# A change to a kernel

A Trainium2 kernel in Tile. Each change is traced through the code before it is run; then its result is given, and at the end why.

## The inputs

From the reference program:

~~~python
D_MODEL = 1024
BATCH = 1
SEQ = 2048
DEPTH = 1
DEC_BATCH = 8
DEC_SEQ = 4
PAST_LEN = 2048
PAGE_SIZE = 128
N_META = 16
ATTN_WIDTH = D_MODEL // 2
SSM_WIDTH = D_MODEL - ATTN_WIDTH
N_HEADS = 4
QK_DIM = 64
HEAD_DIM = 2 * QK_DIM
SSM_GROUP = 16
N_SSM_GROUPS = SSM_WIDTH // SSM_GROUP
SSM_STATE = 64
D_FF = 2816
CONV_WIDTH = 3
Q_BLOCK = 128
EPS = 1e-6
NEG = -1e30
PROJ_WIDTH = 3 * N_HEADS * HEAD_DIM + SSM_WIDTH
kernel_name = "hymba_s5_diffattn_convffn_step"
_first_inputs = setup_inputs
_narrow_inputs = setup_inputs
~~~

The reference program's inputs, by name, type and shape:

~~~text
x_prompt: float32 [1, 2048, 1024]
x_sample: float32 [8, 4, 1024]
cache_k: float32 [1, 160, 128, 4, 128]
cache_v: float32 [1, 160, 128, 4, 128]
state_ssm_re: float32 [1, 8, 32, 64]
state_ssm_im: float32 [1, 8, 32, 64]
state_ffn_conv: float32 [1, 8, 2, 2816]
page_table: int32 [8, 16]
meta_tokens: float32 [16, 1024]
norm1: float32 [1, 1024]
w_in: float32 [1, 1024, 2048]
q_norm: float32 [1, 2, 64]
k_norm: float32 [1, 2, 64]
lam_q: float32 [1, 2, 64]
lam_k: float32 [1, 2, 64]
sub_norm: float32 [1, 128]
ssm_a_re: float32 [1, 32, 64]
ssm_a_im: float32 [1, 32, 64]
ssm_log_dt: float32 [1, 32]
ssm_b_re: float32 [1, 32, 64, 16]
ssm_b_im: float32 [1, 32, 64, 16]
ssm_c_re: float32 [1, 32, 16, 64]
ssm_c_im: float32 [1, 32, 16, 64]
ssm_d: float32 [1, 32, 16]
w_glu: float32 [1, 512, 512]
b_glu: float32 [1, 512]
w_out: float32 [1, 1024, 1024]
norm2: float32 [1, 1024]
w_gate: float32 [1, 1024, 2816]
w_up: float32 [1, 1024, 2816]
ffn_conv_w: float32 [1, 3, 2816]
ffn_conv_b: float32 [1, 2816]
w_down: float32 [1, 2816, 1024]
~~~

## The kernel

This version passes the check below. Parts that the changes do not touch are left out, as marked.

~~~python
import math
from contextlib import ExitStack
import numpy as np
import concourse.bass as bass
import concourse.tile as tile
from concourse import mybir
from concourse.masks import make_identity
F32 = mybir.dt.float32
F32R = mybir.dt.float32r
BF16 = mybir.dt.bfloat16
I32 = mybir.dt.int32
AF = mybir.ActivationFunctionType
ALU = mybir.AluOpType
AX = mybir.AxisListType
PSUM = bass.MemoryType.PSUM
DRAM = bass.MemoryType.DRAM
P = 128
D = 1024
KT = D // P
NM = 16
TP = 2064
NS = 8
TS = 4
T = TP + NS * TS
NT = 17
H = 4
DFF = 2816
FT = DFF // P
G = 32
GC = 16
NST = 64
CH = 8
NJ = TP // CH
NPG = 16
EPS = 1e-6
NEG = -1e30
NU = NJ + 2 * NS
NC = NJ + NS
# ... lines 39 to 44 stand in the diff
class Step:
    def __init__(self, tc, ins, outs):
        self.tc, self.nc, self.i, self.o = tc, tc.nc, ins, outs
    def split(self, hi, lo, src):
        nc = self.nc
        nc.scalar.activation(hi, src, AF.Copy)
        nc.vector.tensor_tensor(out=lo, in0=src, in1=hi.bitcast(F32), op=ALU.subtract)
    def split_scaled(self, hi, lo, src, g):
        nc = self.nc
        nc.scalar.activation(hi, src, AF.Copy, scale=g)
        nc.vector.scalar_tensor_tensor(out=lo, in0=src, scalar=g, in1=hi.bitcast(F32), op0=ALU.mult, op1=ALU.subtract)
    def mm3(self, out, lh, ll, rh, rl, start, stop):
        mm = self.nc.tensor.matmul
        mm(out, lhsT=lh, rhs=rh, start=start, stop=False)
        mm(out, lhsT=lh, rhs=rl, start=False, stop=False)
        mm(out, lhsT=ll, rhs=rh, start=False, stop=stop)
    def rsqrt(self, pool, ss, shape, scale, eps, tag):
        nc = self.nc
        v = pool.tile(shape, F32, name="rs_v", tag=tag + "v")
        y = pool.tile(shape, F32, name="rs_y", tag=tag + "y")
        t = pool.tile(shape, F32, name="rs_t", tag=tag + "t")
        nc.vector.tensor_scalar(out=v, in0=ss, scalar1=scale, scalar2=eps, op0=ALU.mult, op1=ALU.add)
        nc.scalar.activation(t, v, AF.Sqrt)
        nc.vector.reciprocal(y, t)
        nc.vector.tensor_tensor(out=t, in0=y, in1=y, op=ALU.mult)
        nc.vector.tensor_tensor(out=t, in0=t, in1=v, op=ALU.mult)
# ... lines 71 to 77 stand in the diff
        self.identB = cp.tile([P, P], BF16, name="identB")
# ... lines 79 to 90 stand in the diff
        l2 = cp.tile([P, 2], F32, name="l2")
        nc.vector.tensor_reduce(out=l2, in_=lq, axis=AX.X, op=ALU.add)
        le = cp.tile([P, 2], F32, name="le")
        nc.scalar.activation(le, l2, AF.Exp)
        self.nlam = cp.tile([P, 1], F32, name="nlam")
        nc.vector.tensor_tensor(out=self.nlam, in0=le[:, 1:2], in1=le[:, 0:1], op=ALU.subtract)
        nc.vector.tensor_scalar(out=self.nlam, in0=self.nlam, scalar1=-LAM_INIT, scalar2=None, op0=ALU.add)
        self.qTs = cp.tile([P, H, 48], F32, name="qTs")
        self.kTs = cp.tile([P, H, 48], F32, name="kTs")
# ... lines 100 to 106 stand in the diff
        self.OT = dp.tile([H, P, T], F32, name="OT")
        self.RR = dp.tile([H, RRW], F32, name="RR")
        self.TBL = dp.tile([3, G, NST, NJ], F32, name="TBL")
        self.GT = dp.tile([CH, 512, NC], F32, name="GT")
        self.ST = dp.tile([2, 4, P, T], F32, name="ST")
        self.X1 = dp.tile([T, D], F32, name="X1")
        self.XN2 = dp.tile([2, KT, P, T], F32, name="XN2")
# ... lines 114 to 123 left out
    def normed_T(self, pools, xt, n, g, hi, lo):
        nc = self.nc
        wp, pp = pools
        xs = wp.tile([P, D], F32, name="xs", tag="xs")
        ss = wp.tile([P, 1], F32, name="ss", tag="ss")
        nc.scalar.activation(xs[:n], xt[:n], AF.Square, accum_out=ss[:n])
        r = self.rsqrt(wp, ss[:n], [n, 1], 1.0 / D, EPS, "xr")
        if g is None:
            nc.vector.tensor_scalar(out=xs[:n], in0=xt[:n], scalar1=r, scalar2=None, op0=ALU.mult)
        else:
            nc.vector.scalar_tensor_tensor(out=xs[:n], in0=xt[:n], scalar=r, in1=g[:n], op0=ALU.mult, op1=ALU.mult)
        for b in range(2):
            tp = pp.tile([P, 4, P], F32, name="tp", tag="ps")
            for k in range(4):
                kk = 4 * b + k
                nc.tensor.transpose(tp[:, k, :n], xs[:n, kk * P : (kk + 1) * P], self.ident[:n, :n])
            self.split(hi[:, 4 * b : 4 * b + 4, :n], lo[:, 4 * b : 4 * b + 4, :n], tp[:, :, :n])
# ... lines 141 to 144 left out
        tp = pt.tile([P, 512], F32, name="tpg1", tag="ps")
# ... lines 146 to 150 left out
        for gt, nm, f in ((self.gq, "q_norm", 0.125), (self.gk, "k_norm", None)):
# ... lines 152 to 160 left out
            a = wq.tile([P, 512], F32R, name="wh", tag="wh")
            b = wq.tile([P, 512], F32R, name="wl", tag="wl")
# ... lines 163 to 174 left out
                xt = wu.tile([P, D], F32, name="xt", tag="xt", bufs=3)
# ... lines 176 to 208 left out
    def project_kvq(self, kept, xq, wp, wq, pm, pt):
        nc = self.nc
        held = None
        for z, q0 in enumerate((6, 0, 2, 4)):
# ... lines 213 to 221 left out
            for grp in ((0, 2, 1), (1, 2, 0))[z % 2]:
# ... lines 223 to 225 left out
                for x, at, t in xs:
                    n = rows_of(t)
                    c = slice(at, at + n)
                    pj = pm.tile([P, 512], F32, name="pj", tag="pj")
                    for k in range(KT):
                        self.mm3(pj[:n], x[:, 0, k, c], x[:, 1, k, c], ws[k][0], ws[k][1], k == 0, k == KT - 1)
                    (self.put_q, self.put_k, self.put_v)[grp](wp, pt, pj, t, n)
# ... lines 233 to 248 stand in the diff
    def heads_norm(self, wp, pj, n, g):
        nc = self.nc
        wk = wp.tile([P, 2, 512], F32, name="wk", tag="w4", bufs=3)
        sq, kn, kg = wk[:, 0], wk[:, 1], wk[:, 0]
        nc.scalar.activation(sq[:n], pj[:n], AF.Square)
        ss = wp.tile([P, 8], F32, name="hss", tag="hss")
        nc.vector.tensor_reduce(out=ss[:n], in_=sq[:n].rearrange("p (a d) -> p a d", d=64), axis=AX.X, op=ALU.add)
# ... lines 256 to 262 left out
    def heads_T(self, wp, pt, kg, n, keep):
        nc = self.nc
        tp = pt.tile([P, H, P], F32, name="tpk", tag="ps")
# ... lines 266 to 268 left out
        hi, lo = hl[:, 0], hl[:, 1]
# ... lines 270 to 273 left out
    def put_k(self, wp, pt, pj, t, n):
# ... lines 275 to 277 left out
        kp = o["k_prompt"][0, 0].rearrange("t h d -> t (h d)")
# ... lines 279 to 281 left out
        hi, lo = self.heads_T(wp, pt, kg, n, self.kTs)
# ... lines 283 to 287 left out
    def put_q(self, wp, pt, pj, t, n):
        nc = self.nc
        kg = self.heads_norm(wp, pj, n, self.gq)
        m = min(n, TP - t * P)
        hi, lo = self.heads_T(wp, pt, kg, n, self.qTs)
        for c in range(2):
            for s, x in enumerate((hi, lo)):
# ... lines 295 to 388 stand in the diff
                nc.tensor.matmul(dst, lhsT=qs[:, 1, c, qa : qa + M], rhs=kt[c][:, x:y], start=False, stop=not masked)
                if masked:
                    lo_ = max(diag, x)
# ... lines 392 to 455 stand in the diff
        NN = NS * TS
        W = NK + NN
        pt = cp.tile([P, NS], I32, name="pgt")
# ... lines 459 to 461 left out
        idx = cp.tile([P, 8, NS], I32, name="idx")
# ... lines 463 to 466 left out
        for nm in ("cache_k", "cache_v"):
# ... lines 468 to 470 left out
        sel = cp.tile([64, NS, 32], F32, name="sel")
        nc.sync.dma_start(out=sel, in_=i["c_sel"])
        nmask = cp.tile([P, 2, NN], F32, name="nmask")
        nc.sync.dma_start(out=nmask, in_=i["c_new"])
        c01 = cp.tile([P, 2], F32, name="c01")
        nc.sync.dma_start(out=c01, in_=i["c_comp"])
# ... lines 477 to 483 stand in the diff
        qhl = cp.tile([P, 2, H, NN], F32R, name="qhl")
        self.split(qhl[:, 0], qhl[:, 1], self.qTs[:, :, NM:])
        def gather(nm, s, r):
            kt = wp.tile([P, 2, 512], F32, name="kv", tag="kv", bufs=3)
            nc.gpsimd.indirect_dma_start(
                out=kt.rearrange("p t d -> p (t d)"), out_offset=None, in_=rows[nm],
                in_offset=bass.IndirectOffsetOnAxis(ap=idx[:, r, s : s + 1], axis=0))
            return kt
        for half in range(2):
            S = wp.tile([P, W], F32, name="Ss", tag="Ss", bufs=1)
            for pr in range(2):
# ... lines 495 to 497 left out
                for z in range(2):
                    for c in range(2):
                        for s in range(2):
                            dst = qbd[c * 64 : c * 64 + 64, s * 544 : s * 544 + 544].rearrange("p (h x) -> p h x", h=H)[
                                :, :, z * 64 + c * 4 : z * 64 + c * 4 + 4]
                            nc.gpsimd.tensor_copy(dst, qhl[c * 64 : c * 64 + 64, z, :, TS * (s0 + s) : TS * (s0 + s + 1)])
                for r in range(4):
                    Sp = pp.tile([P, 512], F32, name="Sp", tag="ps")
                    for s in range(2):
                        kk = [gather("cache_k", s0 + s, 2 * r + z) for z in range(2)]
                        for h in range(H):
                            tp = pp.tile([P, 4, P], F32, name="tps", tag="ps")
                            for t in range(4):
                                nc.tensor.transpose(tp[:, t], kk[t // 2][:, t % 2, h * P : (h + 1) * P], self.ident)
                            kT = wp.tile([P, 2, 4, P], F32R, name="kT", tag="hl", bufs=4)
                            self.split(kT[:, 0], kT[:, 1], tp)
                            j = s * 4 + h
                            q = qbd[:, j * P : j * P + P]
# ... lines 516 to 522 stand in the diff
            nc.gpsimd.memset(qn, 0.0)
            for s in range(4):
                for c in range(2):
                    dst = qn.rearrange("p (h x) -> p h x", h=H)[c * 64 : c * 64 + 64, :, s * 32 + c * 4 : s * 32 + c * 4 + 4]
                    tk = NM + TS * (half * 4 + s)
                    nc.gpsimd.tensor_copy(dst, self.qTs[c * 64 : c * 64 + 64, :, tk : tk + 4])
            Sn = pp.tile([P, 512], F32, name="Sn", tag="ps")
# ... lines 530 to 532 left out
            nm = wp.tile([P, 1], F32, name="snm", tag="snm")
            nc.vector.tensor_reduce(out=nm, in_=S, axis=AX.X, op=ALU.max, negate=True)
            sm = wp.tile([P, 1], F32, name="ssm", tag="ssm")
# ... lines 536 to 538 left out
            for s in range(4):
                sq = half * 4 + s
                if s % 2 == 0:
                    wT = wp.tile([P, 17, 2, 2, 32], F32R, name="swT", tag="swT", bufs=1)
                    rw = slice(32 * s, 32 * s + 64)
                    for r in range(5):
                        tp = pp.tile([P, 4, P], F32, name="tps2", tag="ps")
                        n, K = (4, P) if r < 4 else (1, NN)
                        for t in range(n):
                            c0 = r * 512 + t * P
# ... lines 549 to 553 left out
                def pv(kb, K, vh, vl):
                    l = wT[:K, kb, s % 2].rearrange("p z q -> p (z q)")
                    nc.tensor.matmul(os_, lhsT=l, rhs=vh, start=(kb == 0), stop=False)
                    nc.tensor.matmul(os_, lhsT=l, rhs=vl, start=False, stop=(kb == 16))
                for r in range(8):
                    vt = gather("cache_v", sq, r)
                    vh = wp.tile([P, 2, 512], F32R, name="vh", tag="hl", bufs=4)
                    nc.scalar.activation(vh, vt, AF.Copy)
                    vl = wp.tile([P, 2, 512], F32R, name="vl", tag="hl", bufs=4)
                    nc.gpsimd.tensor_tensor(out=vl, in0=vt, in1=vh.bitcast(F32), op=ALU.subtract)
# ... lines 564 to 570 stand in the diff
                if sq:
                    nc.vector.tensor_tensor(out=asum, in0=att, in1=asum, op=ALU.add)
# ... lines 573 to 579 stand in the diff
        r = self.rsqrt(wp, ss, [32, H], 1.0 / P, EPS, "sar")
        nc.vector.tensor_tensor(out=a.rearrange("p (h d) -> p h d", h=H), in0=a.rearrange("p (h d) -> p h d", h=H),
                                in1=r.unsqueeze(2).to_broadcast([32, H, P]), op=ALU.mult)
        tp = pp.tile([P, 4, P], F32, name="tps4", tag="ps")
        for h in range(H):
            nc.tensor.transpose(tp[:, h, :32], a[:, h * P : (h + 1) * P], self.ident[:32, :32])
# ... lines 586 to 599 left out
    def ssm_params(self, cp, wp, pp):
        nc, i = self.nc, self.i
        v = nc.vector
        def sm(name, shape=(P, G)):
# ... lines 604 to 623 left out
        nc.scalar.activation(rho, adr, AF.Exp, scale=float(CH))
# ... lines 625 to 729 left out
        tp = pp.tile([P, 512], F32, name="tpd", tag="ps")
# ... lines 731 to 759 left out
    def turns(self, cs, sn):
# ... lines 761 to 763 left out
        with tc.tile_pool(name="tbl", bufs=2, side="right", reuse_waits="tile") as wp:
# ... lines 765 to 794 left out
    def ssm_prepare(self, bk, wp, pp):
        nc = self.nc
        v, gp = nc.vector, nc.gpsimd
        NG = 4
# ... lines 799 to 829 left out
        tp = pp.tile([P, NG, P], F32, name="tpb", tag="ps")
        kp = pp.tile([P, NG, P], F32, name="kpp", tag="ps")
# ... lines 832 to 843 left out
    def ssm_states(self, bk, mats, wp, pp):
        nc = self.nc
        v, gp = nc.vector, nc.gpsimd
        NG = 4
# ... lines 848 to 873 left out
    def ssm_outputs(self, bk, mats, Hh, wp, pp):
        nc = self.nc
        NG = 4
# ... lines 877 to 895 left out
        tp = pp.tile([P, 512], F32, name="tpo2", tag="ps")
# ... lines 897 to 901 left out
    def glu(self, cp, wp, pp):
# ... lines 903 to 906 left out
        tp = pp.tile([P, 512], F32, name="tpbg", tag="ps")
        nc.tensor.transpose(tp[:, :4], bn, self.ident[:4, :4])
        nc.vector.tensor_copy(bg, tp[:, :4])
        wh = cp.tile([P, 4, 512], F32R, name="gwh")
        wl = cp.tile([P, 4, 512], F32R, name="gwl")
# ... lines 912 to 916 left out
        for ja, jb in jr:
# ... lines 918 to 923 left out
            for t0 in (0, 4):
# ... lines 925 to 930 left out
                for m in range(4):
# ... lines 932 to 942 left out
                    if w > nj:
                        hi, lo = [x[:, m, nj * CH : nj * CH + NS * TS].rearrange("p (s t) -> p t s", t=TS) for x in ghl]
                        self.split(hi, lo, sg[:, :, nj:w])
            c0, cn = CH * ja, nj * CH + ns * TS
            for s in range(2):
                nc.sync.dma_start(out=self.ST[s, :, :, c0 : c0 + cn].rearrange("m p t -> p m t"), in_=ghl[s][:, :, :cn].bitcast(F32))
    def load_w_out(self, k0, cp, wp, gain):
        nc, i = self.nc, self.i
        wh, wl = [], []
        for k in range(k0, k0 + H):
            raw = wp.tile([P, D], F32, name="oraw", tag="ot")
            nc.sync.dma_start(out=raw, in_=i["w_out"][0, k * P : (k + 1) * P])
            a = cp.tile([P, D], F32R, name="owh", tag=f"owh{k}")
            b = cp.tile([P, D], F32R, name="owl", tag=f"owl{k}")
            if gain is None:
                self.split(a, b, raw)
            else:
                self.split_scaled(a, b, raw, gain)
            wh.append(a)
            wl.append(b)
        return wh, wl
    def out_ssm(self, cp, wp, pm):
        nc = self.nc
        wh, wl = self.load_w_out(H, cp, wp, None)
        for t in range(NT):
            n = rows_of(t)
            tk = slice(t * P, t * P + n)
            a = wp.tile([P, 2, H, P], F32R, name="sa", tag="sa")
            for s in range(2):
                nc.sync.dma_start(out=a[:, s, :, :n].bitcast(F32), in_=self.ST[s, :, :, tk].rearrange("k p t -> p k t"))
            xt = wp.tile([P, D], F32, name="oxt", tag="oxt")
# ... lines 974 to 1004 stand in the diff
                for k in range(H):
                    self.mm3(po[:n], a[:, 0, k, :n], a[:, 1, k, :n], wh[k][:, c], wl[k][:, c], k == 0, k == H - 1)
                nc.vector.tensor_tensor(out=xt[:n, c], in0=po[:n], in1=xt[:n, c], op=ALU.add)
# ... lines 1008 to 1014 stand in the diff
        nc, i = self.nc, self.i
        self.cw = cw = cp.tile([P, FT, 4], F32, name="cw")
        self.hs = hs = cp.tile([P, FT, NS * 2], F32, name="hs")
# ... lines 1018 to 1033 left out
    def ffn(self, pools):
        nc, i, o = self.nc, self.i, self.o
        xp, wp, pg, pd, pt = pools
        cw, hs, carry = self.cw, self.hs, self.carry
        chunks = [range(f, f + 2) for f in range(0, FT, 2)]
        for blk in range(4):
            t0, t1 = 4 * blk, (4 * blk + 4 if blk < 3 else NT)
            c0 = t0 * P
            c1 = min(t1 * P, T)
            N = c1 - c0
# ... lines 1044 to 1088 left out
    def gate_up(self, f, blk, cols, xs, wp, pg, pt, cw, hs, carry):
        nc, i = self.nc, self.i
        ws = []
        for nm in ("w_gate", "w_up"):
# ... lines 1093 to 1100 left out
        for a, b in cols:
# ... lines 1102 to 1118 left out
            if last:
# ... lines 1120 to 1133 left out
                fs = slice(f * P, (f + 1) * P)
# ... lines 1135 to 1140 left out
    def run(self):
        tc = self.tc
        def pool(name, bufs, **kw):
            return tc.tile_pool(name=name, bufs=bufs, reuse_waits="tile", **kw)
        with ExitStack() as st:
# ... lines 1146 to 1152 stand in the diff
                    with ExitStack() as left:
                        e = left.enter_context
                        pm = e(pool("pjm", 4, space=PSUM))
# ... lines 1156 to 1170 left out
                        for bk in range(8):
                            if bk < 7:
                                mats.append(self.ssm_prepare(bk + 1, sw, pb))
                                Hh.append(self.ssm_states(bk + 1, mats[bk + 1], sw, pb))
                            self.ssm_outputs(bk, mats[bk], Hh[bk], sw, pb)
                        self.ssm_finish(sw, pb)
                        sst.close()
                        with pool("glc", 1, side="right") as gc, pool("glw", 2, side="right") as gw:
                            self.glu(gc, gw, pb)
# ... lines 1180 to 1204 stand in the diff
        "ssm_b_re", "ssm_b_im", "ssm_c_re", "ssm_c_im", "ssm_d", "w_glu", "b_glu", "w_out", "norm2", "w_gate", "w_up",
        "ffn_conv_w", "ffn_conv_b", "w_down"]
# ... lines 1207 to 1224 left out
    for half in range(2):
# ... lines 1226 to 1249 left out
~~~

## The check

Each version is built for the chip and then run in the instruction-level simulator with its race detector on. The run must end, and the outputs must be finite and agree with the reference within bounds. A version can fail by a data race, a semaphore race, a deadlock, NaN or inf, wrong values, a read of memory that it has not written, or a refusal by the build. The simulator fills memory that was never written with NaN and refuses most reads of bytes that still belong to an earlier tile. Tile gives a tile its slot at its first write; tiles of one tag take their slots in the order in which the code first writes them, while other ready work may be reordered; a deadlock over slots is found when the kernel is built.

## Change 1, to the kernel above

~~~diff
--- before.py
+++ after.py
@@ -39,6 +39,7 @@
 GROUPS = [(2 * a, 2 * a + 2) for a in range(7)] + [(14, NT)]
 XW = 2 * P + 48
 RRW = P * NT + NS * TS
+AHEAD = (1,1)
 LAM_INIT = 0.8 - 0.6 * math.exp(-0.3 * 0)
 def rows_of(t):
     return P if t < NT - 1 else T - P * (NT - 1)
@@ -71,7 +72,7 @@
         nc.vector.tensor_scalar(out=t, in0=t, scalar1=-0.5, scalar2=1.5, op0=ALU.mult, op1=ALU.add)
         nc.vector.tensor_tensor(out=y, in0=y, in1=t, op=ALU.mult)
         return y
-    def constants(self, cp):
+    def constants(self, cp, tp):
         nc, i = self.nc, self.i
         self.ident = cp.tile([P, P], F32, name="ident")
         make_identity(nc, self.ident)
@@ -79,12 +80,12 @@
         nc.vector.tensor_copy(self.identB, self.ident)
         self.ones = cp.tile([P, 32], F32, name="ones")
         nc.vector.memset(self.ones, 1.0)
-        cm = cp.tile([P, P], F32, name="cm")
+        cm = tp.tile([P, P], F32, name="cm")
         nc.sync.dma_start(out=cm, in_=i["c_causal"])
         self.maskB = cp.tile([P, P], BF16, name="maskB")
         nc.vector.tensor_copy(self.maskB, cm)
-        lq = cp.tile([P, 2, 64], F32, name="lq")
-        lk = cp.tile([P, 2, 64], F32, name="lk")
+        lq = tp.tile([P, 2, 64], F32, name="lq")
+        lk = tp.tile([P, 2, 64], F32, name="lk")
         nc.sync.dma_start(out=lq, in_=i["lam_q"].to_broadcast([P, 2, 64]))
         nc.sync.dma_start(out=lk, in_=i["lam_k"].to_broadcast([P, 2, 64]))
         nc.vector.tensor_tensor(out=lq, in0=lq, in1=lk, op=ALU.mult)
@@ -100,7 +101,7 @@
     def scratch(self, dp):
         self.KST = dp.tile([H, 2, P, TP], F32, name="KST")
         self.QST = dp.tile([2, H, 2, 64, TP], F32, name="QST")
-        self.VST = dp.tile([2, TP, H * P], F32, name="VST")
+        self.VST = dp.tile([TP, H * P], F32, name="VST")
         self.VNS = dp.tile([NS * TS, H * P], F32, name="VNS")
         self.UT = dp.tile([512, CH, NU], F32, name="UT")
         self.XNT = dp.tile([6, P, 2, KT, 2 * P], F32, name="XNT")
@@ -233,16 +234,11 @@
     def put_v(self, wp, pt, pj, t, n):
         nc, o = self.nc, self.o
         v = wp.tile([P, 512], F32, name="v", tag="w4", bufs=3)
-        vhl = wp.tile([P, 2, 512], F32R, name="vhl", tag="w4r")
-        vh, vl = vhl[:, 0], vhl[:, 1]
         nc.scalar.activation(v[:n], pj[:n], AF.Copy)
-        nc.vector.tensor_copy(vh[:n], v[:n])
-        nc.vector.tensor_tensor(out=vl[:n], in0=v[:n], in1=vh[:n].bitcast(F32), op=ALU.subtract)
         m = min(n, TP - t * P)
         vp = o["v_prompt"][0, 0].rearrange("t h d -> t (h d)")
         nc.sync.dma_start(out=vp[t * P : t * P + m], in_=v[:m])
-        nc.sync.dma_start(out=self.VST[0, t * P : t * P + m], in_=vh[:m].bitcast(F32))
-        nc.sync.dma_start(out=self.VST[1, t * P : t * P + m], in_=vl[:m].bitcast(F32))
+        nc.sync.dma_start(out=self.VST[t * P : t * P + m], in_=v[:m])
         if m < n:
             nc.sync.dma_start(out=o["v_sample"][0].rearrange("s t h d -> (s t) (h d)"), in_=v[m:n])
             nc.sync.dma_start(out=self.VNS, in_=v[m:n])
@@ -295,94 +291,103 @@
                 nc.sync.dma_start(
                     out=self.QST[s, :, c, :, t * P : t * P + m].rearrange("h d t -> d h t"),
                     in_=x[c * 64 : c * 64 + 64, :, :m].bitcast(F32))
-    def attend(self, cp, kp, wp, ps):
-        nc = self.nc
-        self.ssq = cp.tile([P, H, NT], F32, name="ssq")
-        nc.vector.memset(self.ssq, 1.0)
-        units = []
+    def attend(self, half, cp, wp, vp, ps):
+        ahead = AHEAD[half]
+        self.width = P - NM + (TP if half else NM + 1024)
+        if not half:
+            self.ssq = cp.tile([P, H, NT], F32, name="ssq")
+            self.nc.vector.memset(self.ssq, 1.0)
+        todo, last = [], None
         for h in range(H):
-            for g in range(7, -1, -1):
-                tiles = [2 * g + 1, 2 * g + 2] if g else [0, 1, 2]
-                grp = {"h": h, "g": g, "nb": tiles[-1], "e2": []}
-                units += [(grp, qi, qi == tiles[0], qi == tiles[-1]) for qi in tiles]
-        head = {}
-        todo = None
-        for u in units + [None]:
-            if u is not None:
-                grp, qi, first, last = u
-                if head.get("h") != grp["h"]:
-                    head = self.attend_head(grp["h"], kp)
-                grp["head"] = head
-                if first:
-                    self.attend_queries(grp, wp)
-                w = self.attend_scores(grp, qi, wp, ps)
-            if todo is not None:
-                self.attend_weights(*todo[0], wp, ps)
-                if todo[1]:
-                    self.attend_values(todo[0][0], wp, ps)
-            todo = u and ((grp, qi, w), last)
-        r = self.rsqrt(cp, self.ssq, [P, H, NT], 1.0 / P, 0.0, "or")
+            head = self.attend_head(h, half, wp, vp)
+            for g in range(4 * half + 3, 4 * half - (1 if half else 2), -1):
+                tiles = [2 * g + 1, 2 * g + 2] if g >= 0 else [0]
+                grp = {"head": head, "h": h, "nb": tiles[-1], "g": g}
+                self.attend_queries(grp, vp)
+                grp["w"] = [(qi, self.attend_scores(grp, qi, wp, vp, ps)) for qi in tiles]
+                todo.append(grp)
+                if len(todo) > ahead:
+                    self.attend_values(todo.pop(0), wp, ps)
+                    if todo[0]["head"] is not last:
+                        if last is not None:
+                            self.attend_squares(half, last, ps)
+                        last = todo[0]["head"]
+        for grp in todo:
+            self.attend_values(grp, wp, ps)
+        self.attend_squares(half, last, ps)
+        self.attend_rms(half, cp, ps)
+    def attend_rms(self, half, cp, ps):
+        nc = self.nc
+        a, b = (9 * half, 9 + 8 * half)
+        n = b - a
+        r = self.rsqrt(cp, self.ssq[:, :, a:b], [P, H, n], 1.0 / P, 0.0, "or")
         tp = ps.tile([P, 512], F32, name="tpr", tag="tp", bufs=2)
-        nc.tensor.transpose(tp[: H * NT, :P], r.rearrange("p h t -> p (h t)"), self.ident)
-        rr = cp.tile([H * NT, P], F32, name="rr")
-        nc.vector.tensor_copy(rr, tp[: H * NT, :P])
+        nc.tensor.transpose(tp[: H * n, :P], r.rearrange("p h t -> p (h t)"), self.ident)
+        rr = cp.tile([H * n, P], F32, name="rr", tag="rr")
+        nc.vector.tensor_copy(rr, tp[: H * n, :P])
         for h in range(H):
-            nc.sync.dma_start(out=self.RR[h, 0 : NT * P].rearrange("(t p) -> t p", p=P), in_=rr[h * NT : (h + 1) * NT])
-            nc.sync.dma_start(out=self.RR[h : h + 1, NT * P : RRW], in_=self.ones[0:1, 0 : NS * TS])
-    def attend_head(self, h, kp):
-        nc = self.nc
+            nc.sync.dma_start(out=self.RR[h, a * P : b * P].rearrange("(t p) -> t p", p=P), in_=rr[h * n : (h + 1) * n])
+            if half:
+                nc.sync.dma_start(out=self.RR[h : h + 1, NT * P : RRW], in_=self.ones[0:1, 0 : NS * TS])
+    def attend_head(self, h, half, kp, vp):
+        nc = self.nc
+        n = TP if half else NM + 1024
         kt = []
         for c in range(2):
-            kt.append(kp.tile([P, TP], F32R, name="kt", tag="kt", bufs=3))
-            nc.sync.dma_start(out=kt[c].bitcast(F32), in_=self.KST[h, c])
+            kt.append(kp.tile([P, TP], F32R, name="kt", tag="kt", bufs=4))
+            nc.sync.dma_start(out=kt[c][:, :n].bitcast(F32), in_=self.KST[h, c, :, :n])
         vc = []
-        for a in range(4):
-            vt = kp.tile([P, 2, 4, P], F32R, name="vt", tag="vt", bufs=5)
-            for s in range(2):
-                nc.sync.dma_start(
-                    out=vt[:, s].bitcast(F32),
-                    in_=self.VST[s, NM + 512 * a : NM + 512 * (a + 1), h * P : (h + 1) * P].rearrange(
-                        "(m p) d -> p m d", p=P))
+        for a in range(4 if half else 2):
+            vt = kp.tile([P, 4, P], F32, name="vt", tag="vt", bufs=7)
+            nc.sync.dma_start(
+                out=vt, in_=self.VST[NM + 512 * a : NM + 512 * (a + 1), h * P : (h + 1) * P].rearrange("(m p) d -> p m d", p=P))
             vc.append(vt)
-        v0 = kp.tile([P, 2, P], F32R, name="v0", tag="v0", bufs=2)
-        nc.gpsimd.memset(v0.bitcast(F32), 0.0)
-        nc.sync.dma_start(out=v0[P - NM : P].bitcast(F32), in_=self.VST[:, 0:NM, h * P : (h + 1) * P].rearrange("s p d -> p s d"))
-        return {"h": h, "kt": kt, "vc": vc, "v0": v0}
-    def attend_queries(self, grp, wp):
-        nc = self.nc
-        h, g, nb = grp["h"], grp["g"], grp["nb"]
-        q0 = NM + 256 * g if g else 0
-        q1 = NM + 256 * (g + 1)
-        grp["q0"], grp["q1"] = q0, q1
-        qs = wp.tile([P, 2, 2, 272], F32R, name="qs", tag="qs")
+        v0 = kp.tile([P, P], F32, name="v0", tag="v0", bufs=2)
+        nc.gpsimd.memset(v0, 0.0)
+        nc.sync.dma_start(out=v0[P - NM : P], in_=self.VST[0:NM, h * P : (h + 1) * P])
+        qs = None
+        if not half:
+            qs = vp.tile([P, 2, 2, n], F32R, name="qa", tag="qs")
+            self.load_queries(qs, h, 0, n)
+        e2 = kp.tile([P, 9], F32, name="e2", tag="e2", bufs=3)
+        nc.gpsimd.memset(e2, 1.0)
+        o2 = vp.tile([P, n if not half else 1024], F32, name="o2", tag="o2", bufs=2)
+        return {"h": h, "half": half, "qs": qs, "e2": e2, "o2": o2, "q0": NM + 1024 if half else 0, "kt": kt, "vc": vc, "v0": v0}
+    def load_queries(self, qs, h, q0, q1):
         for s in range(2):
             for dup in range(2):
-                nc.sync.dma_start(out=qs[dup * 64 : dup * 64 + 64, s, :, : q1 - q0].bitcast(F32),
-                                  in_=self.QST[s, h, :, :, q0:q1].rearrange("c d t -> d c t"))
-        grp["qs"] = qs
-    def attend_scores(self, grp, qi, wp, ps):
+                self.nc.sync.dma_start(out=qs[dup * 64 : dup * 64 + 64, s, :, : q1 - q0].bitcast(F32),
+                                       in_=self.QST[s, h, :, :, q0:q1].rearrange("c d t -> d c t"))
+    def attend_queries(self, grp, wp):
+        h, g = grp["h"], grp["g"]
+        q0 = NM + 256 * g if g >= 0 else 0
+        q1 = NM + 256 * (g + 1)
+        grp["q0"], grp["q1"], grp["qat"] = q0, q1, q0
+        grp["qs"] = grp["head"]["qs"]
+        if grp["qs"] is None:
+            grp["qat"] = 0
+            qs = grp["qs"] = wp.tile([P, 2, 2, 256], F32R, name="qs", tag="qs", bufs=2)
+            self.load_queries(qs, h, q0, q1)
+    def attend_scores(self, grp, qi, wp, vp, ps):
         nc = self.nc
         qs, kt = grp["qs"], grp["head"]["kt"]
         M = P if qi else NM
         W = NM + P * qi
         Wall = NM + P * grp["nb"]
         qa = (NM + P * (qi - 1) if qi else 0) - grp["q0"]
+        qa += grp["qat"]
         Z = P - NM
         diag = W - M
         nz = -(-W // 512)
         cuts = [W * z // nz // 2 * 2 for z in range(nz + 1)]
-        pw, sums = [], []
+        pw, sums, fs = [], [], []
         for c in range(2):
-            p = wp.tile([P, Z + TP], F32, name="p", tag="p", bufs=4)
-            nms = wp.tile([P, 5], F32, name="nms", tag="nms", bufs=4)
-            sms = wp.tile([P, 5], F32, name="sms", tag="sms", bufs=4)
-            parts = []
+            p = vp.tile([P, self.width], F32, name="p", tag="p", bufs=7 if self.width > 2048 else 7)
+            nms = wp.tile([P, 5], F32, name="nms", tag="nms", bufs=12)
+            sms = wp.tile([P, 5], F32, name="sms", tag="sms", bufs=12)
             for z in range(nz):
                 x, y = cuts[z], cuts[z + 1]
-                if z < 4:
-                    S = ps.tile([P, 512], F32, name="S", tag="S", bufs=4)
-                else:
-                    S = ps.tile([P, 512], F32, name="S2", tag="tp", bufs=2)
+                S = ps.tile([P, 512], F32, name="S", tag="S", bufs=4)
                 dst = S[:M, : y - x]
                 masked = y > diag
                 nc.tensor.matmul(dst, lhsT=qs[:, 0, c, qa : qa + M], rhs=kt[c][:, x:y], start=True, stop=False)
@@ -392,64 +397,82 @@
                     nc.tensor.matmul(dst[:, lo_ - x : y - x], lhsT=self.identB[:, :M],
                                      rhs=self.maskB[:, lo_ - diag : y - diag], start=False, stop=True)
                 nc.vector.tensor_reduce(out=nms[:M, z : z + 1], in_=dst, axis=AX.X, op=ALU.max, negate=True)
-                parts.append((dst, x, y))
-            nm, sm = nms[:, 0:1], sms[:, 0:1]
+                nc.scalar.activation(p[:M, Z + x : Z + y], dst, AF.Exp, bias=nms[:M, z : z + 1], accum_out=sms[:M, z : z + 1])
+            sm, f = sms[:, 0:1], None
             if nz > 1:
-                nm = wp.tile([P, 1], F32, name="nm", tag="nm", bufs=4)
+                nm = wp.tile([P, 1], F32, name="nm", tag="nm", bufs=12)
                 nc.vector.tensor_reduce(out=nm[:M], in_=nms[:M, :nz], axis=AX.X, op=ALU.min)
-            for z, (Sv, x0, x1) in enumerate(parts):
-                nc.scalar.activation(p[:M, Z + x0 : Z + x1], Sv, AF.Exp, bias=nm[:M], accum_out=sms[:M, z : z + 1])
-            if nz > 1:
-                sm = wp.tile([P, 1], F32, name="sm", tag="sm", bufs=4)
-                nc.vector.tensor_reduce(out=sm[:M], in_=sms[:M, :nz], axis=AX.X, op=ALU.add)
+                f = wp.tile([P, 5], F32, name="f", tag="f", bufs=12)
+                nc.scalar.activation(f[:M, :nz], nms[:M, :nz], AF.Exp, scale=-1.0, bias=nm[:M])
+                sm = wp.tile([P, 1], F32, name="sm", tag="sm", bufs=12)
+                nc.vector.scalar_tensor_tensor(out=sms[:M, :nz], in0=f[:M, :nz], scalar=1.0, in1=sms[:M, :nz],
+                                               op0=ALU.mult, op1=ALU.mult, accum_out=sm[:M])
             pw.append(p)
             sums.append(sm)
-        cf = wp.tile([P, 1], F32, name="cf", tag="cf", bufs=4)
+            fs.append(f)
+        cf = wp.tile([P, 1], F32, name="cf", tag="cf", bufs=8)
+        c0 = wp.tile([P, 1], F32, name="c0", tag="c0", bufs=8)
         nc.vector.reciprocal(cf[:M], sums[1][:M])
-        nc.vector.scalar_tensor_tensor(out=cf[:M], in0=sums[0][:M], scalar=cf[:M], in1=self.nlam[:M],
-                                       op0=ALU.mult, op1=ALU.mult)
+        nc.gpsimd.tensor_tensor(out=c0[:M], in0=sums[0][:M], in1=self.nlam[:M], op=ALU.mult)
+        nc.gpsimd.tensor_tensor(out=cf[:M], in0=cf[:M], in1=c0[:M], op=ALU.mult)
         w = pw[0]
         nc.gpsimd.memset(w[:M, 0:Z], 0.0)
-        nc.vector.scalar_tensor_tensor(out=w[:M, Z : Z + W], in0=pw[1][:M, Z : Z + W], scalar=cf[:M], in1=w[:M, Z : Z + W],
-                                       op0=ALU.mult, op1=ALU.add)
+        if nz == 1:
+            nc.vector.scalar_tensor_tensor(out=w[:M, Z : Z + W], in0=pw[1][:M, Z : Z + W], scalar=cf[:M],
+                                           in1=w[:M, Z : Z + W], op0=ALU.mult, op1=ALU.add)
+        else:
+            g = wp.tile([P, 5], F32, name="g", tag="gf", bufs=8)
+            nc.gpsimd.tensor_tensor(out=g[:M, :nz], in0=fs[1][:M, :nz], in1=cf[:M].to_broadcast([M, nz]), op=ALU.mult)
+            for z in range(nz):
+                x = slice(Z + cuts[z], Z + cuts[z + 1])
+                if z % 2 == 1:
+                    nc.gpsimd.tensor_scalar(out=pw[1][:M, x], in0=pw[1][:M, x], scalar1=g[:M, z : z + 1], scalar2=None, op0=ALU.mult)
+                else:
+                    nc.scalar.activation(pw[1][:M, x], pw[1][:M, x], AF.Copy, scale=g[:M, z : z + 1])
+                nc.vector.scalar_tensor_tensor(out=w[:M, x], in0=w[:M, x], scalar=fs[0][:M, z : z + 1], in1=pw[1][:M, x],
+                                               op0=ALU.mult, op1=ALU.add)
         if W < Wall:
             nc.gpsimd.memset(w[:M, Z + W : Z + Wall], 0.0)
-        e2 = wp.tile([P, 1], F32, name="e2", tag="e2", bufs=6)
-        nc.vector.tensor_scalar(out=e2[:M], in0=sums[0][:M], scalar1=sums[0][:M], scalar2=EPS * P, op0=ALU.mult, op1=ALU.mult)
-        grp["e2"].append((e2, M, qa, qi))
+        z = qi - 9 * grp["head"]["half"]
+        nc.gpsimd.tensor_tensor(out=grp["head"]["e2"][:M, z : z + 1], in0=sums[0][:M], in1=sums[0][:M], op=ALU.mult)
         return w
-    def attend_weights(self, grp, qi, w, wp, ps):
-        nc = self.nc
-        M = P if qi else NM
-        qa = (NM + P * (qi - 1) if qi else 0) - grp["q0"]
-        nk = grp["nb"] + 1
-        if "wT" not in grp:
-            grp["wT"] = [wp.tile([P, 4, 2, 272], F32R, name="wT", tag="wT", bufs=5) for _ in range(-(-nk // 4))]
-        for a in range(0, nk, 4):
-            n = min(4, nk - a)
-            tp = ps.tile([P, 4, P], F32, name="tpw", tag="tp", bufs=2)
-            for b in range(n):
-                nc.tensor.transpose(tp[:, b, :M], w[:M, (a + b) * P : (a + b + 1) * P], self.ident[:M, :M])
-            tw = grp["wT"][a // 4]
-            self.split(tw[:, :n, 0, qa : qa + M], tw[:, :n, 1, qa : qa + M], tp[:, :n, :M])
     def attend_values(self, grp, wp, ps):
         nc = self.nc
         h, head, nb = grp["h"], grp["head"], grp["nb"]
         q0, q1 = grp["q0"], grp["q1"]
         N = q1 - q0
         O = ps.tile([P, 512], F32, name="O", tag="O")
-        for m in range(nb + 1):
-            vh, vl = (head["vc"][(m - 1) // 4][:, s, (m - 1) % 4] if m else head["v0"][:, s] for s in range(2))
-            tw = grp["wT"][m // 4]
-            self.mm3(O[:, :N], vh, vl, tw[:, m % 4, 0, :N], tw[:, m % 4, 1, :N], m == 0, m == nb)
-        oT = wp.tile([P, 2, 272], F32, name="oT", tag="oT")
-        nc.scalar.activation(oT[:, 0, :N], O[:, :N], AF.Copy)
-        nc.scalar.activation(oT[:, 1, :N], O[:, :N], AF.Square)
-        nc.sync.dma_start(out=self.OT[h, :, q0:q1], in_=oT[:, 0, :N])
-        SS = ps.tile([P, 512], F32, name="SS", tag="O")
-        for z, (e2, M, qa, qi) in enumerate(grp["e2"]):
-            nc.tensor.matmul(SS[:M, z : z + 1], lhsT=oT[:, 1, qa : qa + M], rhs=self.ones[:, 0:1], start=True, stop=True)
-            nc.vector.tensor_tensor(out=self.ssq[:M, h, qi : qi + 1], in0=SS[:M, z : z + 1], in1=e2[:M], op=ALU.add)
+        for a in range(0, nb + 1, 4):
+            n = min(4, nb + 1 - a)
+            tw = wp.tile([P, 4, 2 * P], F32, name="wT", tag="wT", bufs=3)
+            for qi, w in grp["w"]:
+                M = P if qi else NM
+                qa = (NM + P * (qi - 1) if qi else 0) - q0
+                tp = ps.tile([P, 4, P], F32, name="tpw", tag="tp", bufs=2)
+                for b in range(n):
+                    nc.tensor.transpose(tp[:, b, :M], w[:M, (a + b) * P : (a + b + 1) * P], self.ident[:M, :M])
+                if a % 8 == 0:
+                    nc.scalar.activation(tw[:, :n, qa : qa + M], tp[:, :n, :M], AF.Copy)
+                else:
+                    nc.vector.tensor_copy(tw[:, :n, qa : qa + M], tp[:, :n, :M])
+            for m in range(a, a + n):
+                v = head["vc"][(m - 1) // 4][:, (m - 1) % 4] if m else head["v0"]
+                nc.tensor.matmul(O[:, :N], lhsT=v, rhs=tw[:, m - a, :N], start=(m == 0), stop=(m == nb))
+        oT = wp.tile([P, 2 * P], F32, name="oT", tag="oT", bufs=2)
+        nc.scalar.activation(oT[:, :N], O[:, :N], AF.Copy)
+        nc.gpsimd.tensor_tensor(out=head["o2"][:, q0 - head["q0"] : q1 - head["q0"]], in0=oT[:, :N], in1=oT[:, :N], op=ALU.mult)
+        nc.sync.dma_start(out=self.OT[h, :, q0:q1], in_=oT[:, :N])
+    def attend_squares(self, half, head, ps):
+        nc = self.nc
+        h = head["h"]
+        tiles = range(9 * half, 9 + 8 * half)
+        SS = ps.tile([P, 512], F32, name="SS", tag="tp", bufs=2)
+        for z, qi in enumerate(tiles):
+            at = (NM + P * (qi - 1) if qi else 0) - head["q0"]
+            nc.tensor.matmul(SS[:, z : z + 1], lhsT=head["o2"][:, at : at + P], rhs=self.ones[:, 0:1], start=True, stop=True)
+        n = len(tiles)
+        nc.vector.scalar_tensor_tensor(out=self.ssq[:, h, tiles[0] : tiles[0] + n], in0=head["e2"][:, :n], scalar=EPS * P,
+                                       in1=SS[:, :n], op0=ALU.mult, op1=ALU.add)
     def sample_attention(self, cp, wp, pp):
         nc, i = self.nc, self.i
         NK = NPG * P
@@ -477,7 +500,7 @@
         cvec = cp.tile([P, 1], F32, name="cvec")
         nc.vector.scalar_tensor_tensor(out=cvec, in0=c01[:, 1:2], scalar=self.nlam, in1=c01[:, 0:1], op0=ALU.mult, op1=ALU.add)
         asum = cp.tile([32, 512], F32, name="asum")
-        vn = wp.tile([NN, 512], F32, name="vn", tag="sl")
+        vn = wp.tile([NN, 512], F32, name="vn", tag="sl", bufs=1)
         nc.sync.dma_start(out=vn, in_=self.VNS)
         vnh = cp.tile([NN, 2, 512], F32R, name="vnh")
         self.split(vnh[:, 0], vnh[:, 1], vn)
@@ -516,7 +539,7 @@
                             for z in range(2):
                                 nc.tensor.matmul(Sp, lhsT=q, rhs=kT[:, z].rearrange("p t k -> p (t k)"),
                                                  start=(j == 0 and z == 0), stop=(j == 7 and z == 1))
-                    sl = wp.tile([64, 512], F32, name="sl", tag="sl")
+                    sl = wp.tile([64, 512], F32, name="sl", tag="sl", bufs=1)
                     nc.scalar.activation(sl, Sp[64:128], AF.Copy)
                     nc.vector.tensor_tensor(out=S[64 * pr : 64 * pr + 64, r * 512 : r * 512 + 512], in0=Sp[0:64], in1=sl, op=ALU.add)
             qn = wp.tile([P, 544], F32, name="qn", tag="qbd", bufs=1)
@@ -564,7 +587,7 @@
                     for t in range(2):
                         pv(r * 2 + t, P, vh[:, t], vl[:, t])
                 pv(16, NN, vnh[:, 0], vnh[:, 1])
-                om = wp.tile([64, 512], F32, name="om", tag="sl")
+                om = wp.tile([64, 512], F32, name="om", tag="sl", bufs=1)
                 nc.vector.tensor_tensor(out=om, in0=os_, in1=bm, op=ALU.mult)
                 att = pp.tile([32, 512], F32, name="att", tag="ps")
                 nc.tensor.matmul(att, lhsT=sel[:, sq], rhs=om, start=True, stop=True)
@@ -573,7 +596,7 @@
                 else:
                     nc.vector.tensor_copy(asum, att)
         a = asum
-        sq2 = wp.tile([32, 512], F32, name="sa2", tag="sl")
+        sq2 = wp.tile([32, 512], F32, name="sa2", tag="sl", bufs=1)
         nc.scalar.activation(sq2, a, AF.Square)
         ss = wp.tile([32, H], F32, name="sass", tag="sass")
         nc.vector.tensor_reduce(out=ss, in_=sq2.rearrange("p (h d) -> p h d", h=H), axis=AX.X, op=ALU.add)
@@ -974,31 +997,35 @@
             self.load_x(xt, t)
             for hf in range(2):
                 c = slice(512 * hf, 512 * hf + 512)
-                po = pm.tile([P, 512], F32, name="po", tag="po")
+                po = pm.tile([P, 512], F32, name="po", tag="ps")
                 for k in range(H):
                     self.mm3(po[:n], a[:, 0, k, :n], a[:, 1, k, :n], wh[k][:, c], wl[k][:, c], k == 0, k == H - 1)
                 nc.vector.tensor_tensor(out=xt[:n, c], in0=po[:n], in1=xt[:n, c], op=ALU.add)
             nc.sync.dma_start(out=self.X1[tk], in_=xt[:n])
-    def out_attention(self, tiles, cp, wp, pp):
+    def out_setup(self, cp, wp):
         nc, i = self.nc, self.i
-        g2 = cp.tile([P, D], F32, name="g2")
-        nc.sync.dma_start(out=g2, in_=i["norm2"].to_broadcast([P, D]))
+        self.g2 = cp.tile([P, D], F32, name="g2")
+        nc.sync.dma_start(out=self.g2, in_=i["norm2"].to_broadcast([P, D]))
         gsub = cp.tile([P, 1], F32, name="gsub")
         nc.sync.dma_start(out=gsub, in_=i["sub_norm"].rearrange("a d -> d a"))
         nc.vector.tensor_scalar(out=gsub, in0=gsub, scalar1=1.0 - LAM_INIT, scalar2=None, op0=ALU.mult)
-        wh, wl = self.load_w_out(0, cp, wp, gsub)
+        self.w_att = self.load_w_out(0, cp, wp, gsub)
+    def out_attention(self, tiles, wp, pp):
+        nc = self.nc
+        wh, wl = self.w_att
         for t in tiles:
             n = rows_of(t)
             tk = slice(t * P, t * P + n)
-            xt = wp.tile([P, D], F32, name="oxt", tag="oxt", bufs=2)
+            xt = wp.tile([P, D], F32, name="oxt", tag="oxt", bufs=1)
             nc.sync.dma_start(out=xt[:n], in_=self.X1[tk])
             ot = wp.tile([P, 2, H, P], F32, name="ot", tag="ot")
             nc.sync.dma_start(out=ot[:, 0, :, :n], in_=self.OT[:, :, tk].rearrange("h p t -> p h t"))
             for a, b, f in ((0, NM, 0), (NM, P, P)) if t == 0 else ((0, n, t * P + P - NM),):
                 nc.sync.dma_start(out=ot[:, 1, :, a:b], in_=self.RR[:, f : f + b - a].unsqueeze(0).to_broadcast([P, H, b - a]))
-            nc.vector.tensor_tensor(out=ot[:, 0, :, :n], in0=ot[:, 0, :, :n], in1=ot[:, 1, :, :n], op=ALU.mult)
+            nc.gpsimd.tensor_tensor(out=ot[:, 0, :, :n], in0=ot[:, 0, :, :n], in1=ot[:, 1, :, :n], op=ALU.mult)
             a = wp.tile([P, 2, H, P], F32R, name="oa", tag="oa")
-            self.split(a[:, 0, :, :n], a[:, 1, :, :n], ot[:, 0, :, :n])
+            nc.scalar.activation(a[:, 0, :, :n], ot[:, 0, :, :n], AF.Copy)
+            nc.gpsimd.tensor_tensor(out=a[:, 1, :, :n], in0=ot[:, 0, :, :n], in1=a[:, 0, :, :n].bitcast(F32), op=ALU.subtract)
             for hf in range(2):
                 c = slice(512 * hf, 512 * hf + 512)
                 po = pp.tile([P, 512], F32, name="po", tag="ps")
@@ -1008,7 +1035,7 @@
             nc.sync.dma_start(out=self.X1[tk], in_=xt[:n])
             hi = wp.tile([P, KT, P], F32R, name="xhi", tag="xhi")
             lo = wp.tile([P, KT, P], F32R, name="xlo", tag="xlo")
-            self.normed_T((wp, pp), xt, n, g2, hi, lo)
+            self.normed_T((wp, pp), xt, n, self.g2, hi, lo)
             for s, x in enumerate((hi, lo)):
                 nc.sync.dma_start(out=self.XN2[s, :, :, tk].rearrange("k p t -> p k t"), in_=x[:, :, :n].bitcast(F32))
     def conv_setup(self, cp, sp, pp):
@@ -1146,7 +1173,8 @@
             e = st.enter_context
             cp = e(pool("const", 1))
             dp = e(tc.tile_pool(name="dram", bufs=1, space=DRAM))
-            self.constants(cp)
+            with pool("ctmp", 1, side="right") as tp:
+                self.constants(cp, tp)
             self.scratch(dp)
             with pool("psa", 2, space=PSUM) as pa, pool("psb", 2, space=PSUM) as pb:
                 with ExitStack() as right:
@@ -1180,25 +1208,33 @@
                         self.project_kvq(kept, xq, wp, wq, pm, pa)
                 with pool("cvs", 1, side="right") as sp:
                     self.conv_setup(cp, sp, pb)
-            with ExitStack() as left:
-                e = left.enter_context
-                ps = e(pool("ats", 1, space=PSUM))
-                po = e(pool("osp", 1, space=PSUM))
-                self.attend(e(pool("atc", 1)), e(pool("atk", 2)), e(pool("atw", 2)), ps)
-                with pool("osc", 1, side="right") as oc, pool("osw", 2, side="right") as ow:
-                    self.out_ssm(oc, ow, po)
-            with ExitStack() as left:
+            with ExitStack() as right:
+                with ExitStack() as left:
+                    e = left.enter_context
+                    fil = e(pool("fil", 1, space=PSUM, side="right"))
+                    ps = e(pool("ats", 1, space=PSUM))
+                    cp, wp = e(pool("atc", 1)), e(pool("atw", 2))
+                    for half in range(2):
+                        with pool(f"atp{half}", 2) as vp:
+                            self.attend(half, cp, wp, vp, ps)
+                    with pool("osc", 1, side="right") as oc, pool("osw", 2, side="right") as ow:
+                        self.out_ssm(oc, ow, fil)
+                    oc, ow = right.enter_context(pool("oac", 1, side="right")), right.enter_context(pool("oaw", 1, side="right"))
+                    self.out_setup(oc, ow)
+                    self.out_attention(range(8), ow, fil)
+                left = st
                 e = left.enter_context
                 pb = e(pool("psf", 3, space=PSUM))
                 pg = e(pool("fg", 3, space=PSUM))
                 pd = e(pool("fd", 2, space=PSUM))
                 pools = (e(pool("fx", 1)), e(pool("fw", 2)), pg, pd, pb)
-                with pool("oac", 1, side="right") as oc, pool("oaw", 1, side="right") as ow:
-                    self.out_attention(range(16), oc, ow, pb)
+                self.out_attention(range(8, 16), ow, pb)
+            if 1:
                 with pool("smc", 1, side="right") as sc, pool("smw", 2, side="right") as sw:
                     self.sample_attention(sc, sw, pb)
                 with pool("obc", 1, side="right") as oc, pool("obw", 1, side="right") as ow:
-                    self.out_attention([16], oc, ow, pb)
+                    self.out_setup(oc, ow)
+                    self.out_attention([16], ow, pb)
                 self.ffn(pools)
 _INS = ["x_prompt", "x_sample", "cache_k", "cache_v", "state_ssm_re", "state_ssm_im", "state_ffn_conv", "meta_tokens",
         "norm1", "w_in", "q_norm", "k_norm", "lam_q", "lam_k", "sub_norm", "ssm_a_re", "ssm_a_im", "ssm_log_dt",
~~~

### Trace

1. The hunks, in order.
- `AHEAD = (1,1)`; `constants` takes a second pool `tp` for `cm`, `lq`, `lk`.
- `VST` becomes `[TP, H*P]`; `put_v` drops `vhl` and stores `v` once.
- `attend` runs per half, with a `todo` queue, `attend_rms`, new `attend_head` (tags kt 4, vt 7, v0 2, e2 3, o2 2), `load_queries`, `attend_queries`.
- `attend_scores` uses per-chunk maxima, factors `f`, `g`, p bufs 7, S bufs 4.
- `attend_values` does the transposes (tp 2, wT 3) and writes `o2`; `attend_squares` uses tag tp.
- Tag `sl` gets bufs 1; `out_ssm` uses tag "ps"; `out_attention` splits into `out_setup` and a body that uses GpSimd.
- `run` re-nests its pools.

2. Constants. Are `cm`, `lq`, `lk` read after `ctmp` closes? `maskB` is copied from `cm` and `l2` is reduced from `lq`, both inside `constants`. `maskB`, `l2`, `le` and `nlam` stay in `cp`. Nothing printed reads the temporaries later.

3. V path. `put_v` writes `VST[t*P : t*P+m]`; for t=16, m = min(48, 16) = 16, so rows 0..2063 are covered. Readers take `VST[NM+512a : NM+512(a+1)]`; a=3 ends at 2064, in bounds. `v0` is memset whole, then partitions 112..127 receive keys 0..15. Column block 0 of `w` is 112 zeros and 16 keys, so they match. In `O`, both `v` and `tw` are F32, so operand types agree.

4. Queue order. Half 0: `range(3, -2, -1)` gives g=3,2,1,0,-1; tiles 7,8 / 5,6 / 3,4 / 1,2 / 0. Half 1: `range(7, 3, -1)` gives tiles 15,16 down to 9,10. All 17 tiles occur once.
- Trip 1: todo length 1, nothing.
- Trip 2: pops g=3; `todo[0]` has head 0, `last` is None, so `last`=head 0.
- First group of head 1: pops head 0's last group, then `todo[0]["head"]` differs, so squares of head 0 run after its last values.
- End: the remaining group is drained, then squares of head 3.
Could `todo[0]` be missing? With ahead=1 one element always remains after the pop.

5. Slots of `p`. A group writes four, and the two `w` of the previous group are live: six of seven. If slots rotated, tile 4k+3 would need tile 4k-4, the previous group's first `w`, freed by values that stand later in the code. Does that form a cycle? Those values need only tp, wT, O, oT, o2 and earlier V tiles, none first written by the waiting scores, so they can be scheduled ahead.
vt in half 1: head h+1's fourth tile is the eighth. Again a free slot depends only on head h's values, which need no new vt, kt or query tile. kt 4, v0 2 and qs 2 ask for releases two steps back. o2 of head h+2 is first written after squares of head h. No cycle.

6. Score shapes. Width is 112+1040=1152 in half 0, and the largest `Z+Wall` is 112+1040. In half 1 both are 2176. W=2064: nz=5, cuts 0, 412, 824, 1238, 1650, 2064; each at most 414 columns, inside one bank. W=528: two chunks of 264. Can a chunk be wholly masked for a row? The mask starts at W-128, and every last chunk of a multi-chunk row is at least 264 wide, so it holds unmasked keys.

7. Arithmetic. `nms`=-max_z, `nm`=min=-max, `f`=exp(max_z-max), at most 1. Sum = Σ f·sms; `w` = p0·f0 + p1·f1·cf with cf = nlam·s0/s1. That equals the old single-maximum form. For nz=1, `f` is None and the first branch is taken without it. Does `accum_out` of `scalar_tensor_tensor` add its products? The Trainium skill does not say which operation this call accumulates with; the code relies on add. This stays a residual risk.

8. Operands. GpSimd touches `c0`, `cf`, `g`, `pw[1]`, `e2`, `oT`, `o2`, `ot`, `a`: all SBUF tiles. The Trainium skill's PSUM page bars GpSimd from PSUM; the squares use `oT` in SBUF, not `O`, so this holds. `nlam[:M]` and broadcast `cf[:M]` are fp32.

9. Values. For g=7, nb=16: a=0,4,8,12,16, with n=4,4,4,4,1. Both tiles fill columns 0..127 and 128..255 of `tw`. The shorter tile has `memset(w[:M, Z+W : Z+Wall])`, so transposes read written bytes. For g=-1, M=16, N=16 and one transpose reads `w[:16, 0:128]`. `O` starts at m=0 and stops at m=nb, in its own bank; the interleaved transposes go to tp banks.

10. Squares. Half 0, qi=0 reads `o2[:, 0:128]` although the tile has 16 queries. Columns 16..127 were written by g=0, so no NaN. The extra rows land in `ssq[16:, h, 0]`, finite since `e2` was memset to 1; `RR[16:128]` is never read, as the t=0 reader takes f=0 for 16 values and then f=128. Last: qi=8 at 912..1039, width 1040; half 1 qi=16 at 896..1023, width 1024. Every SS column is a single start/stop matmul, so the cleared bits of the bank, which the Trainium skill describes for `first_mm`, spoil no partial sum.

11. `attend_rms`. Half 0: a=0, b=9, 36 rows; half 1: a=9, b=17, 32 rows. `RR` 0..2175 is covered, then the 32 ones. rr rows h*n match the "(h t)" order.

12. Queries. Half 0 holds 1040 tokens per head and `qat`=q0, so `qa` is the absolute token. Half 1 loads 256 and uses `qat`=0.

13. Space and banks. Attention PSUM: S 4 + tp 2 + O 1 + fil 1 = 8. Afterwards 3+3+2 = 8, with `fil` closed by `left`. SBUF in half 1: p 60928, qs 8192, o2 8192, kt 33024, vt 14336, wT 12288, oT 2048, small ones about 5 KiB, roughly 142 KiB plus the constants, far below 208 KiB. In the FFN stage `oac`/`oaw` sit beside `fx`/`fw` as earlier, with `oxt` one slot smaller.

14. Pool nesting. On the right, `osc`/`osw` close before `oac`/`oaw` open. `right` closes before `smc`. `left = st` keeps `fx`, `fw` and the PSUM pools open through `ffn`. The second `out_setup` refreshes `g2` and `w_att` for tile 16.

15. `sl` with one slot: `vn` is split before the first `sl`; each `sl`, `om` and `sa2` is consumed before the next is written. In `oaw`, `oraw` and `ot` share one slot in turn. `fil` has one bank; `po` is added out before the next write, and tp is split before its successor. Serial, not circular.

16. Weighing. No certain fault was found. The riskiest new access is the 128-column read of `o2` for the 16-query tile, closed by the g=0 write at columns 16..271. The remaining doubts are the accumulation of `accum_out` (wrong values) and slots under overlap. The forecast is a pass.

Verdict before the run: it passes the check (chance of passing: 82 in 100).

### Result

The version passed the check.

## Why change 1 passed

A near version produced NaN or inf:

~~~text
NonfiniteError: X1_102 has 131072 nan elements, 100%
~~~

From that version to this one (the hunks that bear on the fault; 13 others are left out):

~~~diff
--- before.py
+++ after.py
@@ -1210,4 +1218,6 @@
                         with pool(f"atp{half}", 2) as vp:
                             self.attend(half, cp, wp, vp, ps)
+                    with pool("osc", 1, side="right") as oc, pool("osw", 2, side="right") as ow:
+                        self.out_ssm(oc, ow, fil)
                     oc, ow = right.enter_context(pool("oac", 1, side="right")), right.enter_context(pool("oaw", 1, side="right"))
                     self.out_setup(oc, ow)
~~~

The pass rests on X1 having a first writer. `self.X1` is a DRAM tile. `out_attention` starts each tile with `nc.sync.dma_start(out=xt[:n], in_=self.X1[tk])`, adds the attention product and stores the sum back. The values it adds to come from `out_ssm`, whose loop `for t in range(NT)` ends with `nc.sync.dma_start(out=self.X1[tk], in_=xt[:n])`.

In this version `self.out_ssm(oc, ow, fil)` stands before `self.out_attention(range(8), ow, fil)`, so all 17 row tiles are written before the first read in code order. Tile tracks the write-then-read dependency.

The near version goes from the two attention halves straight to `out_setup` and `out_attention`. Its message, `X1_102 has 131072 nan elements, 100%`, names this buffer. 131072 is 128 · 1024, one full `[P, D]` tile, which fits a read of X1 with no writer. The rule comes from the check's statement that unwritten memory is filled with NaN. The 13 other hunks are not printed; the printed one adds the `out_ssm` call, which is the writer that the message shows to be missing.

Within attention, the new read of `o2` at columns 0 to 127 for the 16-query tile is covered by groups -1 and 0, which write columns 0 to 271.

On a chip. No chip run of this version is shown, and a pass in the simulator leaves that open.

The trace in hindsight. The forecast was right. Steps 6, 9, 10 and 11 carried the rewritten attention: the cuts 0, 412, 824, 1238, 1650, 2064, the 36 and 32 rows of `rr`, and the `o2` ranges recount correctly. Step 14 came nearest to the near version's fault, but treated `osc`/`osw` only as pool nesting. The trace nowhere names `out_ssm` as the first writer of X1, so that risk stayed unexamined. Step 7 left the accumulation of `accum_out` open; the pass settles that the outputs stay within bounds in the simulator. Step 5's slot question is settled for the build, since no deadlock was found. The space sum in step 13 rests on constants not fully printed.

To carry over. When a change re-nests pools and moves phases in `run`, list for each DRAM scratch tile that a phase updates in place which earlier call first writes it, and confirm that this call still stands before the first read.
